# A change to a kernel

A Trainium2 kernel in raw Bass. Each change is traced through the code before it is run; then its result is given, and at the end why.

## The inputs

From the reference program:

~~~python
D_MODEL = 1024
BATCH = 1
SEQ = 256
DEPTH = 2
HEAD_DIM = 64
MLA_HEADS = 6
MLA_NOPE = 64
MLA_ROPE = 32
MLA_V = 64
MLA_QK = MLA_NOPE + MLA_ROPE
Q_LORA = 256
KV_LORA = 128
SWA_HEADS = 6
SWA_KV_HEADS = 2
SWA_GROUP = SWA_HEADS // SWA_KV_HEADS
WINDOW = 128
SB_HEADS = 4
BLOCK = 128
NUM_BUCKETS = 32
MAX_DISTANCE = 128
D_FF = 2816
ROPE_THETA = 10000.0
EPS = 1e-6
MLA_WIDTH = MLA_HEADS * MLA_V
SWA_WIDTH = SWA_HEADS * HEAD_DIM
SB_WIDTH = SB_HEADS * HEAD_DIM
D_MIX = MLA_WIDTH + SWA_WIDTH + SB_WIDTH
IN_SIZES = (Q_LORA, KV_LORA, MLA_ROPE,
            SWA_HEADS * HEAD_DIM, SWA_KV_HEADS * HEAD_DIM, SWA_KV_HEADS * HEAD_DIM,
            3 * SB_HEADS * HEAD_DIM)
D_IN = Q_LORA + KV_LORA + MLA_ROPE + (SWA_HEADS + 2 * SWA_KV_HEADS) * HEAD_DIM + 3 * SB_HEADS * HEAD_DIM
RET_HEADS = D_MODEL // 128
RET_QK_DIM = 64
RET_V_DIM = 128
RET_QK = RET_HEADS * RET_QK_DIM
RET_V = RET_HEADS * RET_V_DIM
CHUNK = 128
ROPE_BASE = 10000.0
POOL_WINDOWS = (2, 4, 8, 16)
def setup_inputs(seed=0):
    out = dict(first_inputs(seed))
    for name, value in second_inputs(seed + 1).items():
        if name != "x":
            out[name + "_2"] = value
    return out
def setup_inputs(seed=0):
    import zlib
    import numpy as np
    out = dict(_drawn_inputs(seed))
    spreads = {}
    factors = {'q_a_norm': 4.73,
     'mla_q_norm': 5.117,
     'mla_k_norm': 5.285,
     'swa_q_norm': 4.613,
     'swa_k_norm': 5.065,
     'sinks': 8.0,
     'b_ada_2': 4.198,
     'norm1_2': 8.0,
     'pool_scale_2': 3.045,
     'norm2_2': 7.736,
     'final_norm_2': 2.843}
    for name, (base, spread) in spreads.items():
        noise = np.random.default_rng([zlib.crc32(name.encode()), seed]).standard_normal(out[name].shape)
        drawn = base * np.exp(spread * noise) if base else spread * noise
        out[name] = __import__('jax').numpy.asarray(drawn.astype(out[name].dtype))
    for name, factor in factors.items():
        out[name] = (out[name] * factor).astype(out[name].dtype)
    return out
~~~

## The kernel

This version passes the check below. Parts that the changes do not touch are left out, as marked.

~~~python
from contextlib import ExitStack
import math
import numpy as np
import concourse.bass as bass
from concourse import mybir
F32 = mybir.dt.float32
F32R = mybir.dt.float32r
I32 = mybir.dt.int32
ALU = mybir.AluOpType
ACT = mybir.ActivationFunctionType
AX = mybir.AxisListType.X
P = 128
SEQ = 256
NT = SEQ // P
D = 1024
KD = D // P
# ... lines 17 to 21 left out
WH, WKV, HD = 6, 2, 64
SH = 4
D_IN = QL + KVL + MROPE + (WH + 2 * WKV) * HD + 3 * SH * HD
O_CKV, O_KPE = QL, QL + KVL
O_WQ = O_KPE + MROPE
O_WK = O_WQ + WH * HD
O_WV = O_WK + WKV * HD
O_SB = O_WV + WKV * HD
NBUCKET, MAXDIST = 32, 128
# ... lines 31 to 33 left out
D_IN2 = 2 * RH * RQK + 2 * RH * RV + 512 + 2 * D
SLOT = 1024
RING = 6
STRIPS = DFF // 256
# ... lines 38 to 57 stand in the diff
A_T2 = A_KV + NT * MH * 128
A_KDUP = A_T2 + 9 * 256
A_END1 = A_KDUP + 512
A_QK2 = A_X
# ... lines 62 to 66 left out
def bucket_thresholds():
    n = np.arange(0, MAXDIST + 1)
    half = NBUCKET // 2
    large = half + (np.log(np.maximum(n, 1).astype(np.float32) / half) / math.log(MAXDIST / half)
                    * (NBUCKET - half)).astype(np.int32)
    b = np.where(n < half, n, np.minimum(large, NBUCKET - 1))
    return [int(np.argmax(b >= k)) for k in range(NBUCKET)]
def constants():
    c = np.zeros((P, C_END), np.float32)
    i = np.arange(P)
    row, col = i[:, None], i[None, :]
# ... lines 78 to 80 left out
    causal = np.where(col <= row, 0.0, MASKED)
    c[:, C_MASKC:C_MASKC + P] = causal
    c[:, C_MASKC + 2 * P:C_MASKC + 3 * P] = causal
    c[:, C_MASKW:C_MASKW + P] = causal
    c[:, C_MASKW + P:C_MASKW + 2 * P] = np.where(col > row, 0.0, MASKED)
    c[:, C_MASKW + 2 * P:C_MASKW + 3 * P] = causal
    c[:, C_MASKS:C_MASKS + P] = row < col
    c[:, C_MASKS + P:C_MASKS + 2 * P] = 1.0
    c[:, C_MASKS + 2 * P:C_MASKS + 3 * P] = row < col
# ... lines 90 to 95 stand in the diff
    c[:, C_ROPE2:C_ROPE2 + 64] = np.cos(ang).transpose(1, 0, 2).reshape(P, 64)
    c[:, C_ROPE2 + 64:C_ROPE2 + 128] = np.sin(ang).transpose(1, 0, 2).reshape(P, 64)
    c2 = np.zeros((P, C2_END), np.float32)
    q = np.arange(SEQ)[None, :]
    for h in range(RH):
        g = np.log1p(-(2.0 ** (-5.0 - h)))
        d = q - row
        c2[:, C2_DECAY + 256 * h:C2_DECAY + 256 * (h + 1)] = np.where(d >= 0, np.exp(g * np.maximum(d, 0)), 0.0) * RQK ** -0.5
    for n, w in enumerate(POOLW):
        t = np.arange(SEQ)
        m = ((t[:, None] <= t[None, :]) & (t[None, :] - t[:, None] < w)) / np.minimum(t + 1.0, w)[None, :] - np.eye(SEQ)
# ... lines 107 to 115 left out
def need(eng, sem, value):
    if not isinstance(value, int) or value > 0:
        eng.wait_ge(sem, value)
def build(nc, A, out):
    with ExitStack() as ctx:
        def sb(name, shape, dt=F32):
            return ctx.enter_context(nc.sbuf_tensor(name, shape, dt))
        sems = {}
        def S(name):
            if name not in sems:
                sems[name] = ctx.enter_context(nc.semaphore(name))
            return sems[name]
        raw = sb("weights_raw", [P, RING, SLOT])
        whi = sb("weights_hi", [P, RING, SLOT], F32R)
        wlo = sb("weights_lo", [P, RING, SLOT], F32R)
        hhi = sb("hT_hi", [P, KD, SEQ], F32R)
        hlo = sb("hT_lo", [P, KD, SEQ], F32R)
        ahi = sb("actT_hi", [P, 2, SEQ], F32R)
        alo = sb("actT_lo", [P, 2, SEQ], F32R)
# ... lines 135 to 141 stand in the diff
        silc = sb("silu_cond", [P, 16])
        gq96 = sb("gain_mla", [P, 2, MQK])
        gw64 = sb("gain_window", [P, 2, HD])
        sink = sb("sinks_row", [P, WH])
        rope1 = sb("rope_first", [P, 2, NT, 16])
        stat = sb("stat", [P, 96])
        sclA = sb("scale_cols", [P, 8])
        nmax = sb("neg_max", [P, 24])
        rsum = sb("row_sums", [P, 24])
        esink = sb("sink_exp_t", [P, 12])[:, :]
        latg = sb("latent_gains", [P, 3])
        zero_hi = sb("zero", [P, P], F32R)
        arena = sb("arena", [P, A_END])
        bank = [ctx.enter_context(nc.psum_tensor(f"bank{i}", [P, 512], F32)) for i in range(8)]
        GB = (4, 5)
        ATB, MB = 6, 7
        ident = con[:, C_ID:C_ID + P]
        tri = con[:, C_TRI:C_TRI + P]
        ones = con[:, C_ONES:C_ONES + P]
        ones_col = con[:, C_ONES:C_ONES + 1]
        def ar(off, n):
            return arena[:, off:off + n]
        hf = ar(A_T, 1024).rearrange("p (r n) -> p r n", r=2)
# ... lines 165 to 171 stand in the diff
        kv = ar(A_KV, NT * MH * 128).rearrange("p (t h n) -> p t h n", t=NT, h=MH)
        mlaT = ar(A_T, 12 * SEQ).rearrange("p (h n) -> p h n", h=12)
        pairT = ar(A_T2, 9 * SEQ).rearrange("p (h n) -> p h n", h=9)
        kdup = ar(A_KDUP, NT * 256).rearrange("p (t k r n) -> p t k r n", t=NT, k=WKV, r=2)
        lat = ar(A_T2, NT * 384).rearrange("p (t n) -> p t n", t=NT)
        sc_t = ar(A_S, 768).rearrange("p (r n) -> p r n", r=2)
        pt_t = ar(A_S + 768, 768).rearrange("p (r n) -> p r n", r=2)
# ... lines 179 to 183 left out
        qkT2 = ar(A_T, 2048).rearrange("p (h n) -> p h n", h=8)
        con2 = ar(A_C2, C2_END)
        n = RING
        phases = []
        ffn = dict(first=[], second=[])
        t_index = 0
        for blk in range(2):
            for l in range(DEPTH):
                m0 = MOD_FIRST[2 * blk + l]
                if blk == 0:
                    phases.append(("ffn", n, dict(f=2 * l, gu=A["w_ffn1_gu"][l], down=A["w_ffn1_down"][l], g=V_NORMG + 24 * l, mod=m0, half=0.5)))
                    n += UNITS_FFN
                    phases.append(("mid1", n, dict(l=l, g=V_NORMG + 24 * l + 8, mod=m0 + 3)))
                    n += UNITS_MID1
                    phases.append(("ffn", n, dict(f=2 * l + 1, gu=A["w_ffn2_gu"][l], down=A["w_ffn2_down"][l], g=V_NORMG + 24 * l + 16, mod=m0 + 6, half=0.5)))
                    n += UNITS_FFN
                else:
                    phases.append(("mid2", n, dict(l=l, g=V_N1 + 8 * l, mod=m0)))
# ... lines 202 to 210 stand in the diff
            k = min(2, 9 - 2 * (g - 6))
            return copy(pairT[:, 2 * (g - 6):2 * (g - 6) + k, :].rearrange("p h n -> p (h n)"), bank[g % 4][:, 0:256 * k])
        block = ctx.enter_context(nc.Block())
        @block.sync
        def _(sp):
            sp.dma_start(con[:, :], A["con"]).then_inc(S("const_loaded"), 16)
# ... lines 217 to 239 left out
            for kind, n0, a in phases:
                if kind == "ffn":
                    gu_strip(n0, 0, a["gu"], 0)
                    with sp.Fori(0, STRIPS // 2) as i:
# ... lines 244 to 249 left out
                elif kind == "mid1":
                    l = a["l"]
                    for s in range(3):
                        strip_pairs(n0 + 4 * s, A["w_in"][l], KD, 512 * s, 512)
                    strip_pairs(n0 + 12, A["w_in"][l], KD, 1536, D_IN - 1536)
# ... lines 255 to 265 left out
                    for k in range(0, KD, 2):
                        nn = n0 + 20 + k
                        rows_pair(nn % RING, nn - RING + 2, A["w_out"][l], P * k)
                else:
                    l = a["l"]
                    for s in range(11):
                        strip_pairs(n0 + 4 * s, A["w_in_2"][l], KD, 512 * s, 512)
                    for k in range(0, KD, 2):
# ... lines 274 to 284 left out
                    for k in range(0, KD, 2):
                        nn = n0 + 58 + k
                        rows_pair(nn % RING, nn - RING + 2, A["w_out_2"][l], P * k)
            sp.wait_ge(S("x_done"), len(phases) + 1)
            sp.dma_start(gate_b, A["final_norm_2"].partition_broadcast(P)).then_inc(S("final_gain"), 16)
# ... lines 290 to 293 left out
        def _(pool):
            rows = ar(A_X, 3 * P).rearrange("p (t n) -> p t n", t=3)
# ... lines 296 to 307 left out
            vec_rows(2, V_QA - 256, A["q_a_norm"].rearrange("l (r n) -> (l r) n", n=P), 4)
            vec_rows(2, V_KVA - 256, A["kv_a_norm"].rearrange("l (r n) -> (l r) n", n=P), 2)
            vec_rows(2, V_PS - 256, A["pool_scale_2"].rearrange("l (r n) -> (l r) n", n=P), 8)
# ... lines 311 to 327 stand in the diff
            def then(ins):
                seq[0] += 1
                ins.then_inc(S("act_step"), 1)
                act.wait_ge(S("act_step"), seq[0])
# ... lines 332 to 336 left out
                hi(n % RING, width, 32 * (n // RING), n - RING + 1)
            act.dma_start(gq96[:, 0, :], A["mla_q_norm"][0].partition_broadcast(P)).then_inc(S("gains_loaded"), 16)
            act.dma_start(gq96[:, 1, :], A["mla_k_norm"][0].partition_broadcast(P)).then_inc(S("gains_loaded"), 16)
# ... lines 340 to 351 stand in the diff
            act.wait_ge(S("angles_ready"), 1)
            r1 = rope1[:, :, :, :].rearrange("p a t n -> p (a t n)")
            nc.scalar.activation(r1, r1, ACT.Sin).then_inc(S("rope_ready"), 1)
            tr = [0]
            def norm_stage(k):
                act.wait_ge(S("x_done"), k)
                for t in range(NT):
                    ins = nc.scalar.activation(xn[:, t, :], x[:, t, :], ACT.Square, accum_out=stat[:, t:t + 1])
                ins.then_inc(S("ss_ready"), 1)
                act.wait_ge(S("ms_ready"), k)
                nc.scalar.activation(stat[:, 2:4], stat[:, 2:4], ACT.Sqrt).then_inc(S("rms_ready"), 1)
                act.wait_ge(S("rstd_ready"), k)
                nc.scalar.activation(xn[:, 0, :], x[:, 0, :], ACT.Copy, scale=stat[:, 4:5]).then_inc(S("xn0_ready"), 1)
            def split_groups(dst0, chunks):
                for c in range(0, chunks, 2):
                    w = min(2, chunks - c) * SEQ
                    act.wait_ge(S("hf_ready"), tr[0] + 1)
                    nc.scalar.activation(hhi[:, dst0 + c:dst0 + c + w // SEQ, :].rearrange("p k n -> p (k n)"),
# ... lines 370 to 383 left out
            for kind, n0, a in phases:
                o_n[0] += 1
                norm_stage(o_n[0])
                split_groups(0, KD)
                if kind == "ffn":
                    f = ffn_n[0]
                    ffn_n[0] += 1
                    def silu(j, end):
                        act.wait_ge(S("mm_done"), end)
                        need(act, S("act_ready"), STRIPS * f + j)
# ... lines 394 to 400 left out
                    def units(c, i, lo_, hi_):
                        for u in range(lo_, hi_):
                            m = c + u
                            hi(m % RING, SLOT, 64 * i + 32 * (m // RING), 12 * i + m - RING + 1)
                    units(n0, 0, 0, 4)
                    silu(0, n0 + 4)
# ... lines 407 to 415 stand in the diff
                    units(c, 0, 0, 2)
                    gate_rows(a["half"])
                elif kind == "mid1":
# ... lines 419 to 421 left out
                    if l > 0:
                        act.wait_ge(S("heads_normed"), l)
                        act.wait_ge(S("mix_ready"), l)
                        for dst, src in ((gq96[:, 0, :], "mla_q_norm"), (gq96[:, 1, :], "mla_k_norm"),
                                         (gw64[:, 0, :], "swa_q_norm"), (gw64[:, 1, :], "swa_k_norm"), (sink[:, :], "sinks")):
                            act.dma_start(dst, A[src][l].partition_broadcast(P)).then_inc(S("gains_loaded"), 16)
# ... lines 428 to 440 left out
                    rms_sqrt("lat_ms", stat[:, 8:28])
# ... lines 442 to 453 left out
                    sqq = ar(A_T, NT * 576).rearrange("p (t h n) -> p t h n", t=NT, h=MH)
                    sqk = ar(A_T + NT * 576, NT * 384).rearrange("p (t h n) -> p t h n", t=NT, h=MH)
# ... lines 456 to 459 left out
                    rms_sqrt("head_ms", stat[:, 32:56])
# ... lines 461 to 463 left out
                    for h in range(12):
# ... lines 465 to 467 left out
                        for b, (c0, c1) in enumerate(((0, P), (P, 3 * P))):
                            ins = nc.scalar.activation(sc_t[:, r, c0:c1], sc_t[:, r, c0:c1], ACT.Exp,
                                                       bias=nmax[:, 2 * h + b:2 * h + b + 1], accum_out=rsum[:, 2 * h + b:2 * h + b + 1])
# ... lines 471 to 482 left out
                    for h in range(SH):
# ... lines 484 to 486 left out
                        then(nc.scalar.activation(pt_t[:, r, :], pt_t[:, r, :], ACT.Exp, scale=-1.0))
                        nc.scalar.activation(pt_t[:, r, :], pt_t[:, r, :], ACT.Ln, bias=1.0).then_inc(S("ln_ready"), 1)
# ... lines 489 to 498 left out
                else:
                    m = mid2_n[0]
                    mid2_n[0] += 1
                    def strip(s):
# ... lines 503 to 508 left out
                        elif s >= 7:
# ... lines 510 to 533 left out
                    sqr = ar(A_T, 2048).rearrange("p (t n) -> p t n", t=NT)
# ... lines 535 to 538 left out
                    rms_sqrt("ret_ms", stat[:, 8:24])
# ... lines 540 to 544 left out
                    split_groups(0, KD)
# ... lines 546 to 557 left out
                    split_groups(0, KD)
# ... lines 559 to 563 left out
        def _(dve):
            V = nc.vector
            seq = [0]
            def then(ins):
                seq[0] += 1
                ins.then_inc(S("dve_step"), 1)
                dve.wait_ge(S("dve_step"), seq[0])
            def lo(slot, width, ready):
                dve.wait_ge(S("hi_done"), ready)
                V.tensor_tensor(wlo[:, slot, 0:width], raw[:, slot, 0:width], whi[:, slot, 0:width].bitcast(F32),
                                ALU.subtract).then_inc(S("lo_done"), 1)
            def lo_static(n, width):
                lo(n % RING, width, n + 1)
            V.memset(stat[:, 0:4], 0.0).then_inc(S("lo_done"), RING)
# ... lines 578 to 583 stand in the diff
                sc = silc[:, 8 * cond + k:8 * cond + k + 1]
                if k == 0:
                    need(dve, S("mod_summed"), first_free)
                    V.tensor_scalar(modacc[:, :], w, sc, None, ALU.mult).then_inc(S("mod_used"), 1)
                else:
                    dve.wait_ge(S("mod_used"), m)
                    V.scalar_tensor_tensor(modacc[:, :], w, sc, modacc[:, :], ALU.mult, ALU.add).then_inc(S("mod_used"), 1)
# ... lines 591 to 593 left out
            def mod_store(chunk):
                dve.wait_ge(S("mod_summed"), chunk + 1)
                at = bass.ds(8 * chunk, 8)
                V.tensor_tensor(modc[:, at], bank[MB][:, 0:8], vec[:, at], ALU.add).then_inc(S("mod_stored"), 1)
            for t in range(3):
                dve.wait_ge(S("vecT_ready"), t + 1)
# ... lines 600 to 619 stand in the diff
            c3 = 2 * math.pi - c1 - c2
            for s in range(2):
                V.tensor_scalar(turns[:, s], ang, 1.0 / (2 * math.pi), 0.25 if s == 0 else 0.0, ALU.mult, ALU.add)
            then(V.memset(stat[:, 12:16], 0.0))
            tf = turns.rearrange("p a t n -> p (a t n)")
            then(V.tensor_scalar(tf, tf, magic, None, ALU.add))
            then(V.tensor_scalar(tf, tf, magic, None, ALU.subtract))
            for s in range(2):
                then(V.scalar_tensor_tensor(rope1[:, s], turns[:, s], -c1, ang, ALU.mult, ALU.add))
                then(V.scalar_tensor_tensor(rope1[:, s], turns[:, s], -c2, rope1[:, s], ALU.mult, ALU.add))
                then(V.scalar_tensor_tensor(rope1[:, s], turns[:, s], -c3, rope1[:, s], ALU.mult, ALU.add))
            then(V.tensor_scalar(rope1[:, 0], rope1[:, 0], math.pi / 2, None, ALU.add))
            r1 = rope1[:, :, :, :].rearrange("p a t n -> p (a t n)")
            V.tensor_scalar(r1, r1, 3.1415925, -3.1415925, ALU.min, ALU.max).then_inc(S("angles_ready"), 1)
            dve.wait_ge(S("cond_ready"), 1)
# ... lines 635 to 655 stand in the diff
                tmp = ar(A_T, 4 * heads * half).rearrange("p (q h n) -> p q h n", q=4, h=heads)
                for t in range(NT):
                    x1, x2 = tiles[t][:, :, 0:half], tiles[t][:, :, half:2 * half]
                    c = cos[t].unsqueeze(1).broadcast_to([P, heads, half])
                    s = sin[t].unsqueeze(1).broadcast_to([P, heads, half])
# ... lines 661 to 663 left out
                    then(V.tensor_tensor(tmp[:, 3], x1, s, ALU.mult))
                    V.tensor_tensor(x1, tmp[:, 0], tmp[:, 1], ALU.subtract)
                    ins = V.tensor_tensor(x2, tmp[:, 2], tmp[:, 3], ALU.add)
                    if t < NT - 1:
                        then(ins)
                ins.then_inc(S(sem), 1)
            def mean_eps(ap, count):
                then(V.tensor_scalar(ap, ap, 1.0 / count, EPS, ALU.mult, ALU.add))
            def rooted(name, ap):
                cnt[name] = cnt.get(name, 0) + 1
                dve.wait_ge(S(name + "_root"), cnt[name])
                then(V.reciprocal(ap, ap))
            def norm_stage(k):
                dve.wait_ge(S("ss_ready"), k)
                V.tensor_scalar(stat[:, 2:4], stat[:, 0:2], 1.0 / D, EPS, ALU.mult, ALU.add).then_inc(S("ms_ready"), 1)
                dve.wait_ge(S("rms_ready"), k)
                V.reciprocal(stat[:, 4:6], stat[:, 2:4]).then_inc(S("rstd_ready"), 1)
                dve.wait_ge(S("rstd_ready"), k)
                V.tensor_scalar(xn[:, 1, :], x[:, 1, :], stat[:, 5:6], None, ALU.mult).then_inc(S("xn1_ready"), 1)
            def split_groups(dst0, chunks, scale, shift, products=None):
                def scaled(c):
# ... lines 685 to 689 left out
                    need(dve, S("hlo_done"), g - 1)
                    for k in range(c, min(c + 2, chunks)):
# ... lines 692 to 695 left out
                        else:
                            ins = V.tensor_scalar(dst, src, scale[:, k:k + 1], shift[:, k:k + 1], ALU.mult, ALU.add)
                    ins.then_inc(S("hf_ready"), 1)
                def low(c):
                    g = tr[0] + c // 2
                    w = min(2, chunks - c) * SEQ
                    dve.wait_ge(S("hhi_done"), g + 1)
                    dve.wait_ge(S("hf_ready"), g + 1)
                    V.tensor_tensor(hlo[:, dst0 + c:dst0 + c + w // SEQ, :].rearrange("p k n -> p (k n)"), hf[:, g % 2, 0:w],
                                    hhi[:, dst0 + c:dst0 + c + w // SEQ, :].rearrange("p k n -> p (k n)").bitcast(F32),
                                    ALU.subtract).then_inc(S("hlo_done"), 1)
# ... lines 707 to 714 left out
            def finish_x(k, end):
                dve.wait_ge(S("gate_ready"), k)
                dve.wait_ge(S("mm_done"), end)
                tmp = ar(A_X, 2048).rearrange("p (t n) -> p t n", t=NT)
                for t in range(NT):
                    for h in range(2):
                        c = slice(512 * h, 512 * (h + 1))
                        ins = V.tensor_tensor(tmp[:, t, c], bank[2 * t + h][:, :], gate_b[:, c], ALU.mult)
                then(ins)
                V.tensor_tensor(x[:, :, :], x[:, :, :], tmp, ALU.add).then_inc(S("x_done"), 1)
            def scale_cols(a):
                dve.wait_ge(S("mod_stored"), a["mod"] + 2)
                sc = modc[:, 8 * (a["mod"] + 1):8 * (a["mod"] + 2)]
                then(V.scalar_tensor_tensor(sclA[:, :], sc, 1.0, vec[:, a["g"]:a["g"] + 8], ALU.add, ALU.mult))
            dve.wait_ge(S("x_loaded"), 16)
            V.memset(stat[:, 16:20], 0.0).then_inc(S("x_done"), 1)
            phase = [0]
            ffn_n, mid1_n, mid2_n = [0], [0], [0]
            for kind, n0, a in phases:
                phase[0] += 1
                scale_cols(a)
                norm_stage(phase[0])
                split_groups(0, KD, sclA, modc[:, 8 * a["mod"]:8 * (a["mod"] + 1)])
# ... lines 738 to 744 stand in the diff
                        for t in range(NT):
                            dve.wait_ge(S("silu_done"), 2 * (STRIPS * f + j) + t + 1)
                            if t == 0:
                                need(dve, S("actT_ready"), STRIPS * f + j)
                            ins = V.tensor_tensor(act_t[:, t, :], sg_t[:, t, :], bank[GB[t]][:, 256:512], ALU.mult)
                        ins.then_inc(S("act_ready"), 1)
                    def act_lo(j):
                        dve.wait_ge(S("ahi_done"), STRIPS * f + j + 1)
                        V.tensor_tensor(alo[:, :, :].rearrange("p k n -> p (k n)"), bank[ATB][:, :],
                                        ahi[:, :, :].rearrange("p k n -> p (k n)").bitcast(F32), ALU.subtract).then_inc(S("alo_done"), 1)
                    def units(c, i, lo_, hi_):
                        for u in range(lo_, hi_):
                            m = c + u
                            lo(m % RING, SLOT, 12 * i + m + 1)
                    units(n0, 0, 0, 4)
                    if before is not None:
                        mod_units(0, 8, before, cond_of(before))
                    gated(0)
                    if before is not None:
                        mod_store(before)
# ... lines 765 to 773 stand in the diff
                        if in_loop is not None:
                            mod_store(i + in_loop)
                    c = n0 + 4 + 12 * (STRIPS // 2)
                    act_lo(STRIPS - 1)
                    units(c, 0, 0, 2)
                    finish_x(phase[0], n0 + {"ffn": UNITS_FFN, "mid1": UNITS_MID1, "mid2": UNITS_MID2}[kind])
                elif kind == "mid1":
# ... lines 781 to 794 left out
                    V.tensor_reduce(stat[:, 8:10], sq[:, :, 0:QL], AX, ALU.add)
                    V.tensor_reduce(stat[:, 10:12], sq[:, :, QL:QL + KVL], AX, ALU.add)
                    V.tensor_reduce(stat[:, 28:30], sq[:, :, O_KPE:O_KPE + MROPE], AX, ALU.add)
                    then(V.tensor_reduce(stat[:, 12:28].rearrange("p (t h) -> p t h", t=NT),
                                         sq[:, :, O_WQ:O_WQ + 512].rearrange("p t (h n) -> p t h n", n=HD), AX, ALU.add))
                    mean_eps(stat[:, 8:10], QL)
                    mean_eps(stat[:, 10:12], KVL)
                    V.tensor_scalar(stat[:, 12:28], stat[:, 12:28], 1.0 / HD, EPS, ALU.mult, ALU.add).then_inc(S("lat_ms"), 1)
                    rooted("lat_ms", stat[:, 8:28])
                    for t in range(NT):
                        V.tensor_scalar(lat[:, t, 0:QL], proj[:, t, 0:QL], stat[:, 8 + t:9 + t], None, ALU.mult)
                        ins = V.tensor_scalar(lat[:, t, QL:], proj[:, t, QL:QL + KVL], stat[:, 10 + t:11 + t], None, ALU.mult)
                    ins.then_inc(S("lat_ready"), 1)
                    wq = proj[:, :, O_WQ:O_WQ + 512].rearrange("p t (h n) -> p t h n", n=HD)
                    for t in range(NT):
                        ins = V.tensor_tensor(wq[:, t], wq[:, t], stat[:, 12 + 8 * t:20 + 8 * t].unsqueeze(2).broadcast_to([P, 8, HD]), ALU.mult)
                    V.tensor_copy(latg[:, 0:2], vec[:, V_QA + 2 * l:V_QA + 2 * l + 2])
                    then(V.tensor_copy(latg[:, 2:3], vec[:, V_KVA + l:V_KVA + l + 1]))
                    dve.wait_ge(S("gains_loaded"), 16 * 5 * (l + 1))
                    for t in range(NT):
                        V.tensor_tensor(wq[:, t, 0:WH], wq[:, t, 0:WH], gw64[:, 0:1, :].broadcast_to([P, WH, HD]), ALU.mult)
                        for kvh in range(WKV):
                            ins = V.tensor_tensor(kdup[:, t, kvh], wq[:, t, WH + kvh:WH + kvh + 1].broadcast_to([P, 2, HD]),
                                                  gw64[:, 1:2, :].broadcast_to([P, 2, HD]), ALU.mult)
                    then(ins)
# ... lines 820 to 829 left out
                    sqq = ar(A_T, NT * 576).rearrange("p (t h n) -> p t h n", t=NT, h=MH)
                    sqk = ar(A_T + NT * 576, NT * 384).rearrange("p (t h n) -> p t h n", t=NT, h=MH)
                    hs = stat[:, 32:56].rearrange("p (t h) -> p t h", t=NT)
                    dve.wait_ge(S("sqh_ready"), m + 1)
                    V.tensor_reduce(hs[:, :, 0:MH], sqq, AX, ALU.add)
                    then(V.tensor_reduce(hs[:, :, MH:12], sqk, AX, ALU.add))
                    for t in range(NT):
                        ins = V.tensor_scalar(hs[:, t, MH:12], hs[:, t, MH:12], stat[:, 28 + t:29 + t], None, ALU.add)
                    then(ins)
                    V.tensor_scalar(stat[:, 32:56], stat[:, 32:56], 1.0 / MQK, EPS, ALU.mult, ALU.add).then_inc(S("head_ms"), 1)
                    rooted("head_ms", stat[:, 32:56])
                    for t in range(NT):
                        V.tensor_copy(qk1[:, t, MH:12, 0:MNOPE], kv[:, t, :, 0:MNOPE])
                        ins = V.tensor_copy(qk1[:, t, MH:12, MNOPE:MQK], proj[:, t, O_KPE:O_KPE + MROPE].unsqueeze(1).broadcast_to([P, MH, MROPE]))
                    then(ins)
                    for t in range(NT):
                        ins = V.tensor_tensor(qk1[:, t], qk1[:, t], hs[:, t].unsqueeze(2).broadcast_to([P, 12, MQK]), ALU.mult)
                    then(ins)
                    for t in range(NT):
                        V.tensor_tensor(qk1[:, t, 0:MH], qk1[:, t, 0:MH], gq96[:, 0:1, :].broadcast_to([P, MH, MQK]), ALU.mult)
                        ins = V.tensor_tensor(qk1[:, t, MH:12], qk1[:, t, MH:12], gq96[:, 1:2, :].broadcast_to([P, MH, MQK]), ALU.mult)
                    then(ins)
# ... lines 852 to 882 left out
                    for h in range(SH):
# ... lines 884 to 896 left out
                        V.tensor_tensor(u_, u_, con[:, C_MASKS:C_MASKS + 384], ALU.mult).then_inc(S("stick_ready"), 1)
                        dve.wait_ge(S("stick_sum"), k + 1)
                        then(V.tensor_tensor(z, z, bank[2 + r][:, 0:384], ALU.subtract))
                        V.tensor_tensor(z, z, con[:, C_MASKA:C_MASKA + 384], ALU.add).then_inc(S("zs_ready"), 1)
# ... lines 901 to 917 left out
                    V.tensor_scalar(stat[:, 12:14], stat[:, 12:14], 1.0 / 256, EPS, ALU.mult, ALU.add).then_inc(S("mix_ms"), 1)
# ... lines 919 to 927 left out
                else:
# ... lines 929 to 970 left out
                    V.tensor_scalar(stat[:, 8:24], stat[:, 8:24], 1.0 / RV, EPS, ALU.mult, ALU.add).then_inc(S("ret_ms"), 1)
                    for t in range(NT):
                        for hh in range(2):
                            c = slice(512 * hh, 512 * (hh + 1))
                            ins = V.tensor_tensor(ret[:, t, c], ret[:, t, c], bank[2 * t + hh][:, :], ALU.mult)
                    ins.then_inc(S("ret_taken"), 1)
                    rooted("ret_ms", stat[:, 8:24])
                    dve.wait_ge(S("ret_taken"), m + 1)
                    rv = ret.rearrange("p t (h n) -> p t h n", n=RV)
                    for t in range(NT):
                        ins = V.tensor_tensor(rv[:, t], rv[:, t], rr[:, t].unsqueeze(2).broadcast_to([P, RH, RV]), ALU.mult)
# ... lines 982 to 984 left out
                    split_groups(0, KD, None, None)
                    for u in range(8):
                        lo_static(n0 + 44 + u, SLOT)
                    for g in range(2):
                        dve.wait_ge(S("phi_done"), 2 * m + g + 1)
                        V.tensor_tensor(hlo[:, 2 * g:2 * g + 2, :].rearrange("p k n -> p (k n)"), bank[6 + g][:, :],
                                        hhi[:, 2 * g:2 * g + 2, :].rearrange("p k n -> p (k n)").bitcast(F32), ALU.subtract)\
# ... lines 992 to 996 left out
                    for t in range(NT):
                        for h in range(2):
                            c = slice(512 * h, 512 * (h + 1))
# ... lines 1000 to 1005 left out
                    for t in range(NT):
                        for h in range(2):
                            c = slice(1024 + 512 * h, 1024 + 512 * (h + 1))
                            ins = V.tensor_tensor(gates[:, t, c], gates[:, t, c], bank[2 * t + h][:, :], ALU.mult)
                    then(ins)
                    V.tensor_tensor(gates[:, :, 0:D], gates[:, :, 0:D], gates[:, :, D:2 * D], ALU.add).then_inc(S("merged_ready"), 1)
                    split_groups(0, KD, None, None)
                    for u in range(8):
                        lo_static(n0 + 58 + u, SLOT)
                    finish_x(phase[0], n0 + {"ffn": UNITS_FFN, "mid1": UNITS_MID1, "mid2": UNITS_MID2}[kind])
# ... lines 1016 to 1020 left out
            V.tensor_tensor(xn, xn, gate_b.unsqueeze(1).broadcast_to([P, NT, D]), ALU.mult).then_inc(S("out_ready"), 1)
        @block.tensor
        def _(pe):
            T = nc.tensor
            def products(o, c, t, wh, wl, start, stop, hi_=hhi, lo_=hlo):
                sh, sl = hi_[:, c, P * t:P * (t + 1)], lo_[:, c, P * t:P * (t + 1)]
                T.matmul(o, sh, wh, start=start, stop=False)
                T.matmul(o, sh, wl, start=False, stop=False)
                return T.matmul(o, sl, wh, start=False, stop=stop)
# ... lines 1030 to 1037 left out
            def rows_unit(slot, ready, c, first, last, hi_, lo_):
                pe.wait_ge(S("lo_done"), ready)
                for t in range(NT):
                    for h in range(2):
                        wh = whi[:, slot, 512 * h:512 * (h + 1)]
                        wl = wlo[:, slot, 512 * h:512 * (h + 1)]
                        ins = products(bank[2 * t + h][:, :], c, t, wh, wl, first, last, hi_, lo_)
                ins.then_inc(S("mm_done"), 1)
            pe.wait_ge(S("const_loaded"), 16)
            pe.wait_ge(S("rows_loaded"), 13 * 16)
            rows = ar(A_X, 3 * P).rearrange("p (t n) -> p t n", t=3)
# ... lines 1049 to 1054 stand in the diff
                for k in range(KD):
                    ins = T.matmul(bank[MB][:, k:k + 1], modacc[:, P * k:P * (k + 1)], ones_col, start=True, stop=True)
                ins.then_inc(S("mod_summed"), 1)
            for c in range(2):
                mod_sum(c)
            tr = [0]
            def transposes(src, chunks):
                for c in range(0, chunks, 2):
                    g = tr[0]
                    need(pe, S("hf_ready"), g - 3)
                    for k in range(c, min(c + 2, chunks)):
                        for t in range(NT):
                            ins = T.transpose(bank[TRB[g % 4]][:, 256 * (k - c) + P * t:256 * (k - c) + P * (t + 1)],
# ... lines 1068 to 1070 left out
            def gate_rows(chunk):
                pe.wait_ge(S("mod_stored"), chunk + 1)
                pe.wait_ge(S("hf_ready"), tr[0])
                for k in range(KD):
                    col = modc[:, 8 * chunk + k:8 * chunk + k + 1].broadcast_to([P, P])
                    ins = T.matmul(bank[6 + k // 4][:, P * (k % 4):P * (k % 4 + 1)], col, ident, start=True, stop=True)
                ins.then_inc(S("gate_rows"), 1)
            ph, ffn_n, mid1_n, mid2_n = [0], [0], [0], [0]
            pe.wait_ge(S("zero_ready"), 1)
            for kind, n0, a in phases:
                ph[0] += 1
                pe.wait_ge(S("xn0_ready"), ph[0])
                pe.wait_ge(S("xn1_ready"), ph[0])
                transposes(xn, KD)
                pe.wait_ge(S("hlo_done"), tr[0])
# ... lines 1086 to 1092 stand in the diff
                    def down(c, i, j, last):
                        pe.wait_ge(S("alo_done"), STRIPS * f + j + 1)
                        for u in range(2):
                            rows_unit((c + u) % RING, 12 * i + c + u + 1, u, False, last and u == 1, ahi, alo)
                    def turn(j):
                        pe.wait_ge(S("act_ready"), STRIPS * f + j + 1)
                        for k in range(2):
                            for t in range(NT):
                                ins = T.transpose(bank[ATB][:, 256 * k + P * t:256 * k + P * (t + 1)], act_t[:, t, P * k:P * (k + 1)], ident)
                        ins.then_inc(S("actT_ready"), 1)
                    for b in range(4):
                        T.matmul(bank[b][:, :], zero_hi[:, :], hhi[:, 0:2, :].rearrange("p k n -> p (k n)"), start=True, stop=False)
                    gate_up(n0, 0, 0, 4)
                    if before is not None:
                        mod_sum(before)
                    with pe.Fori(0, STRIPS // 2) as i:
# ... lines 1109 to 1115 left out
                        if in_loop is not None:
                            mod_sum(i + in_loop)
# ... lines 1118 to 1121 left out
                elif kind == "mid1":
# ... lines 1123 to 1147 left out
                    for g in range(11):
                        if g >= 4:
                            pe.wait_ge(S("qkT_copied_act" if g % 2 else "qkT_copied_dve"), (5 if g % 2 else 6) * m + (g - 4) // 2 + 1)
                        for k, src in enumerate(sources[2 * g:2 * g + 2]):
                            for t in range(NT):
                                rows_out = MQK if g < 6 else P
                                ins = T.transpose(bank[g % 4][0:rows_out, 256 * k + P * t:256 * k + P * (t + 1)], src[t], ident)
# ... lines 1155 to 1167 left out
                    def pv(h, probs):
                        v = head(h)[2]
                        c = slice(64 * (h % 8), 64 * (h % 8 + 1))
# ... lines 1171 to 1173 left out
                        T.matmul(bank[b + 1][:, c], probs[:, 2 * P:3 * P], v[1], start=False, stop=True).then_inc(S("pv_done"), 1)
                    for i in range(14):
                        if i < 12:
                            q, k, _ = head(i)
# ... lines 1178 to 1180 left out
                            T.matmul(bank[i % 2][:, P:384], q[:, P:SEQ], k, start=True, stop=True).then_inc(S("scores_ready"), 1)
# ... lines 1182 to 1193 left out
                    for i in range(SH + 2):
                        if i < SH:
                            q, k, _ = head(12 + i)
# ... lines 1197 to 1201 left out
                            T.matmul(bank[i % 2][:, SEQ:384], k[:, P:SEQ], q[:, P:SEQ], start=True, stop=True).then_inc(S("scores_ready"), 1)
                        if 1 <= i <= SH:
# ... lines 1204 to 1211 left out
                            T.matmul(b[:, 2 * P:3 * P], tri, u[:, 2 * P:3 * P], start=True, stop=True).then_inc(S("stick_sum"), 1)
# ... lines 1213 to 1223 left out
                else:
# ... lines 1225 to 1253 left out
                    for i in range(RH + 1):
                        if i < RH:
# ... lines 1256 to 1260 left out
                            T.matmul(bank[6 + i % 2][:, SEQ:384], k[:, P:SEQ], q[:, P:SEQ], start=True, stop=True).then_inc(S("ret_scores"), 1)
                        if i >= 1:
# ... lines 1263 to 1269 left out
                            T.matmul(bank[2 + h // 4][:, c], pr[:, 2 * P:3 * P], v1, start=False, stop=True).then_inc(S("ret_pv"), 1)
# ... lines 1271 to 1281 left out
                    for g in range(4):
                        b, c0 = bank[6 + g // 2], 256 * (g % 2)
# ... lines 1284 to 1319 left out
def kernel(**inputs):
# ... lines 1321 to 1323 left out
    arrays, A = {}, {}
    con, con2 = constants()
# ... lines 1326 to 1328 left out
        A[name] = nc.dram_tensor("in_" + name, a.shape, mybir.dt.from_np(a.dtype), kind="ExternalInput").ap()
# ... lines 1330 to 1333 left out
~~~

## The check

Each version is built for the chip and then run in the instruction-level simulator with its race detector on. The run must end, and the outputs must be finite and agree with the reference within bounds. A version can fail by a data race, a semaphore race, a deadlock, NaN or inf, wrong values, a read of memory that it has not written, or a refusal by the build. The simulator fills memory that was never written with NaN and refuses most reads of bytes that still belong to an earlier tile.

## Change 1, to the kernel above

~~~diff
--- before.py
+++ after.py
@@ -38,20 +38,31 @@
 UNITS_FFN = 4 * STRIPS + 2 * STRIPS
 UNITS_MID1 = 16 + 2 + 2 + 8
 UNITS_MID2 = 44 + 8 + 2 + 4 + 8
-MOD_RING = 2
+MOD_RING = 4
 MOD_FIRST = [0, 9, 18, 24]
 N_MOD = 30
+MOD_START = [(("w_mod", 0), 0, 2)]
+MOD_BESIDE = [[(("w_mod", 0), 2, 8)],
+              [(("w_mod", 0), 8, 9), (("w_mod", 1), 0, 4)],
+              [(("w_mod", 1), 4, 9)],
+              [(("w_ada_2", 0), 0, 5)],
+              [(("w_ada_2", 0), 5, 6), (("w_ada_2", 1), 0, 5)],
+              [(("w_ada_2", 1), 5, 6)]]
+MOD_PLAN = [(2, 3), (None, 8), (None, 13), (None, 18), (23, 24), (29, None)]
 C_ID, C_TRI, C_ONES = 0, 128, 256
 C_MASKC, C_MASKW, C_MASKS = 384, 768, 1152
 C_MASKA = 1536
 C_FREQ = 1920
 C_ROPE2 = C_FREQ + 16
-C_END = C_ROPE2 + 4 * 32
+C_THR = C_ROPE2 + 4 * 32
+C_END = C_THR + 1
 C2_DECAY, C2_POOL = 0, RH * 256
 C2_END = C2_POOL + 4 * 384
 A_T = 0
 A_S = 3072
 A_X = 4608
+A_MOD = A_X + 2048
+A_BIAS = A_MOD + 4096
 A_PROJ = A_X
 A_QK = A_PROJ + NT * D_IN
 A_KV = A_QK + NT * 2 * MH * MQK
@@ -90,6 +101,9 @@
     c[:, C_MASKA:C_MASKA + 384] = np.where(c[:, C_MASKS:C_MASKS + 384] > 0, 0.0, MASKED)
     half = MROPE // 2
     c[:, C_FREQ:C_FREQ + half] = np.float32(10000.0) ** (-np.arange(half, dtype=np.float32) / np.float32(half))
+    thr = bucket_thresholds()
+    thr[0] = -2.0 ** 30
+    c[:, C_THR] = np.tile(np.array(thr, np.float32), P // NBUCKET)
     half = RQK // 2
     f = np.float32(10000.0) ** (-np.arange(half, dtype=np.float32) / np.float32(half))
     ang = (np.arange(SEQ, dtype=np.float32)[:, None] * f[None, :]).astype(np.float64).reshape(NT, P, half)
@@ -135,7 +149,6 @@
         x = sb("x", [P, NT, D])
         con = sb("con", [P, C_END])
         bias = sb("window_bias", [P, WH, 384])
-        modw = sb("mod_weights", [P, MOD_RING, D])
         modacc = sb("mod_acc", [P, D])
         modc = sb("mod_cols", [P, 8 * N_MOD])
         vec = sb("vectors", [P, 3 * P])
@@ -165,7 +178,17 @@
         act_t = ar(A_T + 1024, 512).rearrange("p (t n) -> p t n", t=NT)
         sg_t = ar(A_T + 1536, 512).rearrange("p (t n) -> p t n", t=NT)
         gate_b = ar(A_S, 1024)
+        modw = ar(A_MOD, MOD_RING * D).rearrange("p (r n) -> p r n", r=MOD_RING)
         xn = ar(A_X, 2048).rearrange("p (t n) -> p t n", t=NT)
+        pos_i = ar(A_BIAS, 2).bitcast(I32)
+        pos_q = ar(A_BIAS + 2, SEQ).bitcast(I32)
+        pos_k = ar(A_BIAS + 258, 64).bitcast(I32).rearrange("p (t n) -> p t n", t=NT)
+        relb, relb1 = ar(A_BIAS + 322, WH), ar(A_BIAS + 328, WH)
+        posf_i, posf_q = ar(A_BIAS + 334, 2), ar(A_BIAS + 336, SEQ)
+        posf_k = ar(A_BIAS + 592, 64).rearrange("p (t n) -> p t n", t=NT)
+        bstep, ang = ar(A_BIAS + 656, WH), ar(A_BIAS + 662, 32).rearrange("p (t n) -> p t n", t=NT)
+        turns = ar(A_BIAS + 694, 64).rearrange("p (a t n) -> p a t n", a=2, t=NT)
+        reached = ar(A_T, 4096).rearrange("p (k q) -> p k q", k=32)
         proj = ar(A_PROJ, NT * D_IN).rearrange("p (t n) -> p t n", t=NT)
         qk1 = ar(A_QK, NT * 12 * MQK).rearrange("p (t h n) -> p t h n", t=NT, h=12)
         mix = ar(A_QK, 2048).rearrange("p (t n) -> p t n", t=NT)
@@ -202,9 +225,6 @@
                     n += UNITS_MID2
                     phases.append(("ffn", n, dict(f=4 + l, gu=A["w_ffn_in_2"][l], down=A["w_ffn_out_2"][l], g=V_N2 + 8 * l, mod=m0 + 3, half=1.0)))
                     n += UNITS_FFN
-        mod_plan = [(2, 3), (None, 8), (None, 13), (None, 18), (23, 24), (29, None)]
-        def strip_end(n0, j):
-            return n0 + 4 if j == 0 else n0 + 4 + 6 * (j - 1) + 4
         def copy_qk(copy, g):
             if g < 6:
                 return copy(mlaT[0:MQK, 2 * g:2 * g + 2, :].rearrange("p h n -> p (h n)"), bank[g % 4][0:MQK, :])
@@ -311,17 +331,26 @@
             def mod_load(w, k, col, slot, wait):
                 need(pool, S("mod_used"), wait)
                 pool.dma_start(modw[:, slot, :], w[k * P:(k + 1) * P, bass.ds(col, D)]).then_inc(S(f"mod_loaded{slot}"), 16)
-            mats = [(A["w_mod"][0], 9), (A["w_mod"][1], 9), (A["w_ada_2"][0], 6), (A["w_ada_2"][1], 6)]
-            for q, (w, count) in enumerate(mats):
-                m0 = 8 * MOD_FIRST[q]
-                first = 0
-                if q == 0:
-                    for k in range(KD):
-                        mod_load(w, k, 0, k % MOD_RING, k - MOD_RING + 1)
-                    first = 1
-                with pool.Fori(first, count) as c:
-                    for k in range(KD):
-                        mod_load(w, k, D * c, k % MOD_RING, 8 * c + m0 + k - MOD_RING + 1)
+            m = 0
+            f = 0
+            for k, (kind, _, _) in enumerate([("start", 0, 0)] + phases):
+                if kind == "mid1" or kind == "mid2":
+                    continue
+                need(pool, S("x_done"), k if k > 1 else 0)
+                for w, c0, c1 in (MOD_START if kind == "start" else MOD_BESIDE[f]):
+                    if m == 0:
+                        for c in range(c0, c1):
+                            for q in range(KD):
+                                mod_load(A[w[0]][w[1]], q, D * c, q % MOD_RING, 8 * c + q - MOD_RING + 1)
+                    elif c1 - c0 == 1:
+                        for q in range(KD):
+                            mod_load(A[w[0]][w[1]], q, D * c0, q % MOD_RING, 8 * m + q - MOD_RING + 1)
+                    else:
+                        with pool.Fori(0, c1 - c0) as c:
+                            for q in range(KD):
+                                mod_load(A[w[0]][w[1]], q, D * c + D * c0, q % MOD_RING, 8 * c + 8 * m + q - MOD_RING + 1)
+                    m += c1 - c0
+                f += kind == "ffn"
         @block.scalar
         def _(act):
             seq = [0]
@@ -340,12 +369,14 @@
             act.dma_start(gw64[:, 0, :], A["swa_q_norm"][0].partition_broadcast(P)).then_inc(S("gains_loaded"), 16)
             act.dma_start(gw64[:, 1, :], A["swa_k_norm"][0].partition_broadcast(P)).then_inc(S("gains_loaded"), 16)
             act.dma_start(sink[:, :], A["sinks"][0].partition_broadcast(P)).then_inc(S("gains_loaded"), 16)
-            relb = ar(A_T, NBUCKET * WH)
-            keyp = ar(A_T + 256, SEQ).bitcast(I32)
-            qpos = ar(A_T + 512, NT).bitcast(I32)
-            act.dma_start(relb, A["rel_bias"].rearrange("b h -> (b h)").partition_broadcast(P)).then_inc(S("pos_loaded"), 16)
-            act.dma_start(keyp, A["positions"][0].partition_broadcast(P)).then_inc(S("pos_loaded"), 16)
-            act.dma_start(qpos, A["positions"][0].rearrange("(t p) -> p t", p=P), allow_slow_non_contiguous=True).then_inc(S("pos_loaded"), 16)
+            act.dma_start(pos_i, A["positions"][0].rearrange("(t p) -> p t", p=P), allow_slow_non_contiguous=True).then_inc(S("pos_loaded"), 16)
+            act.dma_start(pos_q, A["positions"][0].partition_broadcast(P)).then_inc(S("pos_loaded"), 16)
+            act.wait_ge(S("zero_ready"), 2)
+            for g in range(4):
+                r = slice(NBUCKET * g, NBUCKET * (g + 1))
+                act.dma_start(pos_k[r], A["positions"][0].rearrange("(t g n) -> g t n", t=NT, g=4)[g].partition_broadcast(NBUCKET)).then_inc(S("pos_loaded"), 16)
+                act.dma_start(relb[r], A["rel_bias"]).then_inc(S("pos_loaded"), 16)
+                act.dma_start(relb1[NBUCKET * g + 1:NBUCKET * (g + 1)], A["rel_bias"][0:NBUCKET - 1]).then_inc(S("pos_loaded"), 16)
             act.wait_ge(S("vec_ready"), 1)
             nc.scalar.activation(silc[:, 0:8], vec[:, V_C1:V_C1 + 8], ACT.Silu)
             nc.scalar.activation(silc[:, 8:16], vec[:, V_C2:V_C2 + 8], ACT.Silu).then_inc(S("cond_ready"), 1)
@@ -407,9 +438,9 @@
                     with act.Fori(0, STRIPS // 2) as i:
                         for s in range(2):
                             c = n0 + 4 + 6 * s
-                            units(c, i, 0, 2)
+                            units(c, i, 0, 4)
                             act_hi(2 * i + s, 12 * i + c)
-                            units(c, i, 2, 6)
+                            units(c, i, 4, 6)
                             silu(2 * i + s + 1, 12 * i + c + 4)
                     c = n0 + 4 + 12 * (STRIPS // 2)
                     act_hi(STRIPS - 1, c)
@@ -578,6 +609,7 @@
             V.memset(stat[:, 4:8], 0.0).then_inc(S("mm_done"), RING)
             V.memset(stat[:, 8:12], 0.0).then_inc(S("hi_done"), RING)
             V.memset(zero_hi[:, :].bitcast(F32), 0.0).then_inc(S("zero_ready"), 1)
+            V.memset(relb1, 0.0).then_inc(S("zero_ready"), 1)
             def mod_unit(k, m, chunk, cond, first_free):
                 dve.wait_ge(S(f"mod_loaded{k % MOD_RING}"), 16 * (8 // MOD_RING) * chunk + 16 * (k // MOD_RING + 1))
                 w = modw[:, k % MOD_RING, :]
@@ -600,20 +632,29 @@
                 r = P if t < 2 else V_ROWS2
                 ins = V.tensor_copy(vec[:, t * P:t * P + r], bank[t][:, 0:r])
             ins.then_inc(S("vec_ready"), 1)
-            dve.wait_ge(S("pos_loaded"), 48)
+            dve.wait_ge(S("pos_loaded"), 14 * 16)
             dve.wait_ge(S("const_loaded"), 16)
-            keyp = ar(A_T + 256, SEQ).bitcast(I32)
-            qpos = ar(A_T + 512, NT).bitcast(I32)
-            relb = ar(A_T, NBUCKET * WH)
-            keyf, qf = ar(A_T + 520, SEQ), ar(A_T + 780, NT)
-            V.tensor_copy(keyf, keyp)
-            then(V.tensor_copy(qf, qpos))
-            ang = ar(A_T + 800, 32).rearrange("p (t n) -> p t n", t=NT)
-            turns = ar(A_T + 840, 64).rearrange("p (a t n) -> p a t n", a=2, t=NT)
+            V.tensor_copy(posf_i, pos_i)
+            V.tensor_copy(posf_q, pos_q)
+            V.tensor_copy(posf_k, pos_k)
+            then(V.tensor_tensor(bstep, relb, relb1, ALU.subtract))
             freq = con[:, C_FREQ:C_FREQ + 16]
             for t in range(NT):
-                ins = V.tensor_scalar(ang[:, t, :], freq, qf[:, t:t + 1], None, ALU.mult)
-            then(ins)
+                ins = V.tensor_scalar(ang[:, t, :], freq, posf_i[:, t:t + 1], None, ALU.mult)
+            then(V.tensor_scalar(posf_q, posf_q, con[:, C_THR:C_THR + 1], None, ALU.subtract))
+            for b, (q0, kb) in enumerate(((0, 0), (P, 0), (P, 1))):
+                if b:
+                    dve.wait_ge(S("bias_summed"), b)
+                V.tensor_tensor(reached, posf_q[:, q0:q0 + P].unsqueeze(1).broadcast_to([P, 32, P]),
+                                posf_k[:, kb, :].unsqueeze(2).broadcast_to([P, 32, P]), ALU.is_ge).then_inc(S("reached"), 1)
+                dve.wait_ge(S("bias_summed"), b + 1)
+                for g in range(2):
+                    c = P * b + 64 * g
+                    V.tensor_tensor(bias[:, :, c:c + 64], bank[3 + g][:, 0:384].rearrange("p (k h) -> p h k", h=WH),
+                                    con[:, C_MASKW + c:C_MASKW + c + 64].unsqueeze(1).broadcast_to([P, WH, 64]), ALU.add)
+                then(V.memset(stat[:, 20:21], 0.0))
+                if b < 2:
+                    V.memset(stat[:, 21:22], 0.0).then_inc(S("bias_taken"), 1)
             magic = 1.5 * 2.0 ** 23
             c1 = 6.28125
             c2 = float(np.float32(2 * math.pi - c1))
@@ -635,21 +676,6 @@
             for c in range(2):
                 mod_units(0, 8, c, 0)
                 mod_store(c)
-            thr = bucket_thresholds()
-            rel = ar(A_S, 384)
-            ge = ar(A_S + 384, 384)
-            step_t = ar(A_T + 920, NBUCKET * WH)
-            V.tensor_scalar(rel[:, 0:P], keyf[:, 0:P], qf[:, 0:1], -1.0, ALU.subtract, ALU.mult)
-            V.tensor_scalar(rel[:, P:384], keyf, qf[:, 1:2], -1.0, ALU.subtract, ALU.mult)
-            then(V.tensor_tensor(step_t[:, WH:], relb[:, WH:], relb[:, 0:(NBUCKET - 1) * WH], ALU.subtract))
-            for h in range(WH):
-                ins = V.tensor_scalar(bias[:, h, :], con[:, C_MASKW:C_MASKW + 384], relb[:, h:h + 1], None, ALU.add)
-            then(ins)
-            for b in range(1, NBUCKET):
-                then(V.tensor_scalar(ge, rel, float(thr[b]), None, ALU.is_ge))
-                for h in range(WH):
-                    ins = V.scalar_tensor_tensor(bias[:, h, :], ge, step_t[:, WH * b + h:WH * b + h + 1], bias[:, h, :], ALU.mult, ALU.add)
-                then(ins)
             tr, turned = [0], [0]
             cnt = {}
             def rope(tiles, cos, sin, heads, half, sem):
@@ -738,7 +764,7 @@
                 if kind == "ffn":
                     f = ffn_n[0]
                     ffn_n[0] += 1
-                    before, in_loop = mod_plan[f]
+                    before, in_loop = MOD_PLAN[f]
                     def cond_of(c):
                         return 0 if c < 18 else 1
                     def gated(j):
@@ -765,9 +791,9 @@
                     with dve.Fori(0, STRIPS // 2) as i:
                         for s in range(2):
                             c = n0 + 4 + 6 * s
-                            units(c, i, 0, 2)
+                            units(c, i, 0, 4)
                             act_lo(2 * i + s)
-                            units(c, i, 2, 6)
+                            units(c, i, 4, 6)
                             gated(2 * i + s + 1)
                             if in_loop is not None:
                                 mod_units(4 * s, 4 * s + 4, i + in_loop, cond_of(in_loop + 4))
@@ -1049,6 +1075,14 @@
             for t in range(3):
                 r = P if t < 2 else V_ROWS2
                 T.transpose(bank[t][:, 0:r], rows[0:r, t, :], ident[0:r, 0:r]).then_inc(S("vecT_ready"), 1)
+            for b in range(3):
+                pe.wait_ge(S("reached"), b + 1)
+                if b:
+                    pe.wait_ge(S("bias_taken"), b)
+                for k in range(P):
+                    g, r = k // 32, slice(NBUCKET * (k // 32), NBUCKET * (k // 32 + 1))
+                    ins = T.matmul(bank[3 + k // 64][:, WH * (k % 64):WH * (k % 64 + 1)], reached[r, k % 32, :], bstep[r], start=True, stop=True)
+                ins.then_inc(S("bias_summed"), 1)
             def mod_sum(chunk):
                 pe.wait_ge(S("mod_used"), 8 * chunk + 8)
                 need(pe, S("mod_stored"), chunk)
@@ -1086,7 +1120,7 @@
                 if kind == "ffn":
                     f = ffn_n[0]
                     ffn_n[0] += 1
-                    before, in_loop = mod_plan[f]
+                    before, in_loop = MOD_PLAN[f]
                     def gate_up(c, i, lo_, hi_):
                         for u in range(lo_, hi_):
                             strip_unit((c + u) % RING, 12 * i + c + u + 1, u, u == 3, GB, 512)
~~~

### Trace

1. The diff, hunk by hunk.
 - Constants: `MOD_RING` becomes 4. `MOD_START`, `MOD_BESIDE`, `MOD_PLAN`, `C_THR`, `A_MOD` and `A_BIAS` are new.
 - `modw` moves from its own tensor into the arena, and position, bias and `reached` views are added there.
 - `mod_plan` and `strip_end` are removed.
 - Pool loads mod chunks phase by phase, with waits on `x_done`.
 - ACT makes 14 position and bias DMAs, twelve of them after `zero_ready` 2.
 - ACT and DVE: `units(c, i, 0, 4)` now precedes `act_hi`/`act_lo`.
 - DVE: `relb1` memset, new bias loop, old bias block removed.
 - PE: 3 × 128 small matmuls into banks 3 and 4, with `reached`, `bias_summed` and `bias_taken`.

2. Arena addresses. `A_MOD` = 4608 + 2048 = 6656 and `modw` covers 6656..10752. `A_BIAS` views run from 10752 to 10752 + 758 = 11510. `reached` covers 0..4096, while `rows` and `xn` start at 4608. FFN users (`hf`, `act_t`, `sg_t`, `gate_b`, `xn`, `tmp`) all end by 6656, so none meets `modw`. In mid1, `proj` covers 4608..8256 and `qk1` 8256..10560, so `modw` does alias those. Is every load kept out of mid phases?

3. Pool plan by hand. `STRIPS` is 11, so five loop trips.
 - f=0 consumes chunk 2, then 3..7; `MOD_BESIDE[0]` loads 2..7.
 - f=1 consumes 8..12; loads are 8, then `w_mod` 1 columns 0..3, which are chunks 9..12.
 - f=2 takes 13..17, and f=3 takes 18..22.
 - f=4 takes 23, then 24..28.
 - f=5 takes 29.
 
 Loads and uses agree, so nothing is in flight when an FFN ends. The FFN after mid1 is k=3 and waits `x_done` 3. `x_done` starts at 1 and gains one per phase, so 3 means mid1 has finished. f=3 has k=6, f=4 has k=8 and f=5 has k=10, each just after its mid phase. DVE waits `mod_summed` through `mod_store` before `finish_x`, so ACT's writes to `proj` after `x_done` follow the last read of `modw`.

4. Ring arithmetic. Load u = 8m+q goes to slot u%4 and waits `mod_used` ≥ u-3, which is the use of load u-4. The start form gives 8c+q-3, the single form 8m+q-3, and the loop form 8c+8m+q-3. For chunk 2, q=0 that is 13: load 12 used. `mod_loaded{slot}` gains 32 per chunk, and DVE waits 32·chunk + 16·(k//4+1). For chunk 2, k=5 that is 64+32 = 96, the sixth load of slot 1. Correct, and each slot has one DMA in flight.

5. `con2` sits at `A_C2`, which is in left-out lines, as is its load. Whether it lies above 11510 cannot be read here; no printed line puts it under `modw`.

6. Position data. `pos_loaded` gets 2 + 4·3 = 14 increments of 16; the wait is `14 * 16`. `relb1` is zeroed on all partitions and raises `zero_ready` to 2; ACT waits for it before the DMAs write rows 32g+1..32g+31. Row 32g stays 0, so `bstep` there is rel_bias[0]. PE's wait for `zero_ready` 1 is met by the earlier memset on the in-order DVE. `pos_k` group g holds keys 128t+32g+n, matching `reached[r, k % 32, :]` with g = k//32.

7. Values. `posf_q` minus `thr` is compared ≥ `posf_k`, which is q-k ≥ thr[b]; bucket 0 uses -2^30 and is always reached. The sum of steps up to the reached bucket is the bias the old loop built. Blocks (0,0), (P,0), (P,1) match the old columns 0:128, 128:256, 256:384. The PSUM view "(k h) -> h k" is [P,6,64], added to mask columns of the same 64 keys. Agrees.

8. Ordering of the bias loop. The producers `posf_k`, `posf_i` and `bstep` are fenced by `then`, and `posf_q` by the second `then`. For b=1 DVE waits `bias_summed` 1 before rewriting `reached`; PE waits `reached` 2 and `bias_taken` 1 before rewriting banks 3 and 4. `bias_taken` comes from a memset after `then(memset)`, so both PSUM reads have finished. For b=2 there is no `bias_taken`; later PE use of these banks follows `xn1_ready`, which DVE raises much later. Banks 0..2 for `vecT` are separate.

9. The small matmuls. lhsT is [32,128] at partition 0, 32, 64 or 96, rhs [32,6] at the same start, output 128 partitions × 6 fp32; 64·6 = 384 columns fit a bank. Each has `start=True`, `stop=True` on disjoint columns, so cleared bits cost nothing. Start 96 is a legal row tile by the Trainium skill's TensorE page. Does k=31 (row tile 0) beside k=32 (row tile 1), both into bank 3, collide? The Trainium skill's PSUM page says different row tiles may not access one bank at the same time, and these instructions have no wait between them. The same happens at 95/96 in bank 4. On silicon this is a hazard at six columns. Both writes are on one queue, and the TensorE page has MATMULs start and complete in program order; whether the simulator's detector models row-tile overlap is not stated. This stays open as the leading risk.

10. Startup deadlock. DVE's memsets come before its waits; ACT's DMAs need only `zero_ready` 2; DVE bias needs `pos_loaded` and PE; PE needs `vecT` work and `reached`; ACT's `vec_ready` comes from DVE before the bias loop. Pool's chunk loads need `mod_used` from DVE after the bias. No cycle.

11. Units moved. Unit c+3 needs `mm_done` ≥ c-2. ACT's preceding `silu` already waited c_prev+4 = c-2. First trip: c = n0+4, needs n0+2; `silu(0, n0 + 4)` covers it. Units c+4 and c+5 need c-1 and c, the previous down units, still after `act_hi`. DVE's `lo` follows `hi_done`. SP's raw slots need only earlier `lo`. No wait on turn j is moved ahead of its producer.

12. Space falls: 8 KiB of `modw` goes and `con` grows by one column. DVE operands are legal: one PSUM input per instruction and [P,1] scalars.

13. Forecast: counts, aliases and values close. The riskiest new access is DMA into `modw` over `proj`, closed by `need(pool, S("x_done"), ...)` and the plan of step 3. What remains is adjacent row tiles in one bank, possible as a reported bank conflict; a pass is the likelier result.

Verdict before the run: it passes the check (chance of passing: 70 in 100).

### Result

The version failed with a data race.

~~~text
PsumBankConflict: PSUM bank conflict (core 0): PE WRITE(bank3) and the earlier PE WRITE(bank3) both use PSUM bank 3, partitions 0-31, and nothing orders them: the earlier instruction is PE instruction #35 and engine PE is only synchronized with PE instructions through #3. PSUM collision: two Tensor Engine matmuls from different row tiles (stationary operands at SBUF partitions 0 and 32, tiling mode 32x128) write the same PSUM bank quadrant (partitions 0-127 and 0-127) without ordering. The PE array runs different row tiles of one tiling mode concurrently; on trn2 this is NRT error 1004 (PSUM_COLLISION) at 4 or more fp32 columns per matmul and silently wrong sums at 1-2 columns.
Prior Instruction I-6374 :  PE Matmult out=[dt.float32@bank3_set+186:[[512, 128], [1, 6]]] in=[dt.float32@arena_set+11408:[[15360, 32], [1, 6]], dt.float32@arena_set+3968:[[15360, 32], [1, 128]]] start_tensor_calc=True stop_tensor_calc=True tile_size=(32, 128) tile_position=(0, 0) 
Current Instruction I-6375 :  PE Matmult out=[dt.float32@bank3_set+192:[[512, 128], [1, 6]]] in=[dt.float32@arena_set+502928:[[15360, 32], [1, 6]], dt.float32@arena_set+491520:[[15360, 32], [1, 128]]] start_tensor_calc=True stop_tensor_calc=True tile_size=(32, 128) tile_position=(32, 0) 
~~~

## Trying a fix

Step 9 found this fault. Columns 186 and 192 of `bank3` are k=31 and k=32, written from row tiles (0, 0) and (32, 0) with no ordering. The 95/96 boundary in `bank[4]` has the same fault. Each row tile needs its own bank; startup banks 3 to 6 suffice.

~~~diff
--- before.py
+++ after.py
@@ -649,8 +649,8 @@
                                 posf_k[:, kb, :].unsqueeze(2).broadcast_to([P, 32, P]), ALU.is_ge).then_inc(S("reached"), 1)
                 dve.wait_ge(S("bias_summed"), b + 1)
-                for g in range(2):
-                    c = P * b + 64 * g
-                    V.tensor_tensor(bias[:, :, c:c + 64], bank[3 + g][:, 0:384].rearrange("p (k h) -> p h k", h=WH),
-                                    con[:, C_MASKW + c:C_MASKW + c + 64].unsqueeze(1).broadcast_to([P, WH, 64]), ALU.add)
+                for g in range(4):
+                    c = P * b + 32 * g
+                    V.tensor_tensor(bias[:, :, c:c + 32], bank[3 + g][:, 0:192].rearrange("p (k h) -> p h k", h=WH),
+                                    con[:, C_MASKW + c:C_MASKW + c + 32].unsqueeze(1).broadcast_to([P, WH, 32]), ALU.add)
                 then(V.memset(stat[:, 20:21], 0.0))
                 if b < 2:
@@ -1082,5 +1082,5 @@
                 for k in range(P):
                     g, r = k // 32, slice(NBUCKET * (k // 32), NBUCKET * (k // 32 + 1))
-                    ins = T.matmul(bank[3 + k // 64][:, WH * (k % 64):WH * (k % 64 + 1)], reached[r, k % 32, :], bstep[r], start=True, stop=True)
+                    ins = T.matmul(bank[3 + g][:, WH * (k % 32):WH * (k % 32 + 1)], reached[r, k % 32, :], bstep[r], start=True, stop=True)
                 ins.then_inc(S("bias_summed"), 1)
             def mod_sum(chunk):
~~~

Row tile g alone writes `bank[3 + g]`, 32·6 = 192 columns, and DVE reads four blocks of 32 keys, so block width and mask columns still match. `bias_summed` and `bias_taken` still fence all four banks, and later use of banks 5 and 6 follows `xn1_ready`. `MB` is 7, so `mod_sum` is untouched. The first run stopped in the first bias block, so a later fault in the left-out `A_C2` placement or the moved units could still show; a pass is likelier. Chance of passing: 80 in 100.

The patched version passed the check.

The run confirms that the collision is gone, 95/96 included, and the patch cures the fault. It was not run on a chip. It keeps the whole change, adds no wait, and gives up two more PSUM banks at startup and two further DVE adds per bias block. "Each row tile needs its own bank" overstates it: a wait between row tiles would also do. No other printed place shows the slip.

## Why change 1 failed

The rule comes from the message and the Trainium skill's PSUM page: two TensorE writes from different row tiles of one tiling mode into one bank and quadrant must be ordered by software, and disjoint columns do not help. Before the change the bias was built by DVE alone, in `V.scalar_tensor_tensor` over `ge`, so these matmuls did not exist.

A chip would be harmed too: at six fp32 columns the skill page gives error 1004, which was measured at four or more.

The trace in hindsight. Step 9 found the pair and quoted the right rule, then left it open. It set against that rule that MATMULs "start and complete in program order". That order does not keep two matmuls apart: the same TensorE page describes row tiles running concurrently, with starts about 4 ns apart, and the PSUM page leaves it to software to order these writes. Two numbers in the printed code settled it: `k // 64` for the bank against `k // 32` for the partitions. The forecast then treated a pair that nothing orders as only a possible conflict and put 70 on a pass.

Step 9's other pair, 95/96 in bank 4, is the same fault, but the first run stopped before it. In the patched version keys 64-95 and 96-127 go to banks 5 and 6. Step 8's account, that `bias_taken` guards reuse of banks 3 and 4, holds but covers only DVE against PE.

To carry over. When many small matmuls with fewer than 128 contraction rows are packed into PSUM, compare the index that picks the operands' start partition with the index that picks the bank: two row tiles of one tiling mode writing one bank quadrant need separate banks, or a wait or an explicit drain, even on one queue and at disjoint columns.
